# A change to a kernel

A Trainium2 kernel in Tile. Each change is traced through the code before it is run; then its result is given, and at the end why.

## The inputs

From the reference program:

~~~python
D_MODEL = 1024
BATCH = 1
SEQ = 256
DEPTH = 2
HEAD_DIM = 64
MOBA_HEADS = 8
MOBA_BLOCK = 256
MOBA_TOPK = 3
SB_HEADS = 8
MLA_HEADS = 8
MLA_Q_LORA = 256
MLA_KV_LORA = 128
MLA_NOPE = 64
MLA_ROPE = 32
MLA_V = 64
MLA_QK = MLA_NOPE + MLA_ROPE
ROPE_THETA = 500000.0
PARTIAL_ROT = HEAD_DIM // 4
Q_BLOCK = 128
D_FF = 2816
N_BRANCH = 3
BRANCH_W = 512
N_SUB = 3
EPS = 1e-6
MOBA_W = MOBA_HEADS * HEAD_DIM
SB_W = SB_HEADS * HEAD_DIM
SPLIT_1 = 3 * MOBA_W
SPLIT_2 = SPLIT_1 + 3 * SB_W
SPLIT_3 = SPLIT_2 + MLA_Q_LORA
SPLIT_4 = SPLIT_3 + MLA_KV_LORA
SPLIT_5 = SPLIT_4 + MLA_ROPE
N_IN = SPLIT_5 + N_BRANCH * D_MODEL
kernel_name = 'hybrid_moba_stickbreak_mla_macaron'
_drawn_inputs = setup_inputs
def setup_inputs(seed: int = 0) -> dict:
    key = jax.random.key(seed)
    ks = jax.random.split(key, 20)
    f32 = jnp.float32
    nrm = lambda k, shape, fan: jax.random.normal(k, shape, f32) * fan ** -0.5
    return {
        'x': jax.random.normal(ks[0], (BATCH, SEQ, D_MODEL), f32),
        'c': jax.random.normal(ks[1], (BATCH, D_MODEL), f32),
        'ada_w': 0.2 * nrm(ks[2], (DEPTH, D_MODEL, N_SUB * 3 * D_MODEL), D_MODEL),
        'ada_b': 0.01 * jax.random.normal(ks[3], (DEPTH, N_SUB * 3 * D_MODEL), f32),
        'norm_pre': 1.0 + 0.05 * jax.random.normal(ks[4], (DEPTH, N_SUB, D_MODEL), f32),
        'norm_post': 1.0 + 0.05 * jax.random.normal(ks[5], (DEPTH, N_SUB, D_MODEL), f32),
        'ffn_w_gate': nrm(ks[6], (DEPTH, 2, D_MODEL, D_FF), D_MODEL),
        'ffn_w_up': nrm(ks[7], (DEPTH, 2, D_MODEL, D_FF), D_MODEL),
        'ffn_w_down': nrm(ks[8], (DEPTH, 2, D_FF, D_MODEL), D_FF),
        'mix_w_in': nrm(ks[9], (DEPTH, D_MODEL, N_IN), D_MODEL),
        'mix_b_gate': 0.1 * jax.random.normal(ks[10], (DEPTH, N_BRANCH, D_MODEL), f32),
        'mla_q_norm': 1.0 + 0.05 * jax.random.normal(ks[11], (DEPTH, MLA_Q_LORA), f32),
        'mla_w_uq': nrm(ks[12], (DEPTH, MLA_Q_LORA, MLA_HEADS * MLA_QK), MLA_Q_LORA),
        'mla_kv_norm': 1.0 + 0.05 * jax.random.normal(ks[13], (DEPTH, MLA_KV_LORA), f32),
        'mla_w_ukv': nrm(ks[14], (DEPTH, MLA_KV_LORA, MLA_HEADS * (MLA_NOPE + MLA_V)), MLA_KV_LORA),
        'mix_w_branch': nrm(ks[15], (DEPTH, N_BRANCH, BRANCH_W, D_MODEL), BRANCH_W),
        'mix_w_out': nrm(ks[16], (DEPTH, D_MODEL, D_MODEL), D_MODEL),
    }
def setup_inputs(seed=0):
    import zlib
    import numpy as np
    out = dict(_drawn_inputs(seed))
    spreads = {}
    factors = {'mla_q_norm': 4.768}
    for name, (base, spread) in spreads.items():
        noise = np.random.default_rng([zlib.crc32(name.encode()), seed]).standard_normal(out[name].shape)
        drawn = base * np.exp(spread * noise) if base else spread * noise
        out[name] = __import__('jax').numpy.asarray(drawn.astype(out[name].dtype))
    for name, factor in factors.items():
        out[name] = (out[name] * factor).astype(out[name].dtype)
    return out
~~~

## The kernel

This version passes the check below.

~~~python
import math
from contextlib import ExitStack
import numpy as np
import concourse.bass as bass
import concourse.tile as tile
from concourse import mybir
from concourse._compat import with_exitstack
from concourse.masks import make_identity
F32 = mybir.dt.float32
F32R = mybir.dt.float32r
BF = mybir.dt.bfloat16
AF = mybir.ActivationFunctionType
OP = mybir.AluOpType
AX = mybir.AxisListType
D = 1024
S = 256
DFF = 2816
KC = D // 128
EPS = 1e-6
NEG = -1e30
@with_exitstack
def trunk(ctx, tc, x, c, vecs, ada_w, w_gate, w_up, w_down, w_in, w_uq, w_ukv, w_branch, w_out, rope, out):
    nc = tc.nc
    depth = ada_w.shape[0]
    PSUM = bass.MemoryType.PSUM
    const = ctx.enter_context(tc.tile_pool(name="const", bufs=1))
    res = ctx.enter_context(tc.tile_pool(name="res", bufs=1))
    rawp = ctx.enter_context(tc.tile_pool(name="rawp", bufs=2))
    hip = ctx.enter_context(tc.tile_pool(name="hip", bufs=6))
    lop = ctx.enter_context(tc.tile_pool(name="lop", bufs=6))
    adap = ctx.enter_context(tc.tile_pool(name="adap", bufs=2))
    small = ctx.enter_context(tc.tile_pool(name="small", bufs=2))
    psum = ctx.enter_context(tc.tile_pool(name="psum", bufs=1, space=PSUM))
    def ps(cols=S, rows=128, kind="lin"):
        t = psum.tile([128, 512], F32, name=kind, bufs={"lin": 4, "att": 3, "sum": 1}[kind])
        return t[:rows, :cols]
    ident = const.tile([128, 128], F32, name="ident")
    make_identity(nc, ident)
    identb = const.tile([128, 128], BF, name="identb")
    nc.vector.tensor_copy(identb, ident)
    onesn = {}
    for n in (D, 256, 128):
        onesn[n] = const.tile([128, 1], F32, name=f"ones{n}")
        nc.vector.memset(onesn[n], 1.0 / n)
    epst = const.tile([128, 1], F32, name="epst")
    nc.vector.memset(epst, EPS)
    scr_stack = ExitStack()
    scr = scr_stack.enter_context(tc.tile_pool(name="scr", bufs=1))
    zf = scr.tile([128, 128], F32, name="zf")
    nc.gpsimd.memset(zf, 0.0)
    mf = scr.tile([128, 128], F32, name="mf")
    nc.gpsimd.affine_select(out=mf, in_=zf, compare_op=OP.is_ge, fill=NEG, base=0,
                            pattern=[[-1, 128]], channel_multiplier=1)
    mask_qk = const.tile([128, 128], BF, name="mask_qk")
    nc.vector.tensor_copy(mask_qk, mf)
    mf2 = scr.tile([128, 128], F32, name="mf2")
    nc.gpsimd.affine_select(out=mf2, in_=zf, compare_op=OP.is_gt, fill=NEG, base=0,
                            pattern=[[1, 128]], channel_multiplier=-1)
    mask_kq = const.tile([128, 128], BF, name="mask_kq")
    nc.vector.tensor_copy(mask_kq, mf2)
    negones = const.tile([128, 128], F32, name="negones")
    nc.gpsimd.memset(negones, -1.0)
    negtri = const.tile([128, 128], F32, name="negtri")
    nc.gpsimd.affine_select(out=negtri, in_=negones, compare_op=OP.is_ge, fill=0.0, base=0,
                            pattern=[[-1, 128]], channel_multiplier=1)
    def table_after(name, *behind):
        with ExitStack() as es:
            for ins in behind:
                es.enter_context(tc.issue_after(ins.ins))
            nc.scalar.preload_act_table_set(name)
    LOG_EXP = "natural_log_exp_and_others"
    SQRT = "sqrt_and_others"
    nvec = [depth * 24, depth * 72, depth * 24, depth * 24, depth * 2, depth]
    vt = const.tile([128, sum(nvec)], F32, name="vecs")
    gpre, adab, gpost, bgate, qng, kvng = [vt[:, sum(nvec[:i]):sum(nvec[:i + 1])] for i in range(len(nvec))]
    adab = adab.rearrange("p (l n) -> p l n", l=depth)
    ropet = const.tile([128, 4, S], F32, name="ropet")
    xTt = res.tile([128, KC, S], F32, name="xT")
    xT = [xTt[:, k, :] for k in range(KC)]
    cb = const.tile([128, D], F32, name="cb")
    crow = scr.tile([1, D], F32, name="crow")
    one = scr.tile([1, 128], F32, name="one")
    nc.vector.memset(one, 1.0)
    nc.sync.dma_start(crow, c)
    for k in range(0, KC, 2):
        nc.sync.dma_start(xTt[:, k:k + 2, :], x[:, k:k + 2, :])
    nc.sync.dma_start(vt, vecs)
    for i in range(0, D, 512):
        p = ps(512)
        nc.tensor.matmul(p, one, crow[:, i:i + 512], start=True, stop=True)
        silu = nc.scalar.activation(cb[:, i:i + 512], p, AF.Silu)
    table_after(SQRT, silu)
    scr_stack.close()
    modc = const.tile([128, depth, 9, KC], F32, name="modc")
    def ada_dot(raw, l, i, k):
        nc.vector.scalar_tensor_tensor(raw, raw, 1.0, cb, op0=OP.mult, op1=OP.mult, accum_out=modc[:, l, i, k:k + 1])
    ada_todo = [(l, i, k) for l in range(depth) for i in range(9) for k in range(KC)][2 * KC:]
    ada_pos = [0]
    anchor = []
    def ada_until(l, s, part):
        n = min(24 * (3 * l + s) + int(24 * part), len(ada_todo))
        while ada_pos[0] < n:
            al, i, k = ada_todo[ada_pos[0]]
            raw = adap.tile([128, D], F32, name="ada")
            nc.sync.dma_start(raw, ada_w[al, i * D + k * 128:i * D + k * 128 + 128, :])
            with tc.issue_after(anchor[-1].ins):
                ada_dot(raw, al, i, k)
            if k == KC - 1:
                nc.vector.tensor_add(modc[:, al, i, :], modc[:, al, i, :], adab[:, al, i * KC:i * KC + KC])
            ada_pos[0] += 1
    hold = []
    def wsplit(src, kc, ncols, into=None, raws=None):
        step = max(1, min(kc, 1024 // ncols))
        src = src.rearrange("(k p) n -> p k n", p=128)
        if raws is None:
            raw = rawp.tile([128, kc, ncols], F32, name="raw")
            nc.sync.dma_start(raw, src)
            raws = [raw[:, a:min(kc, a + step), :] for a in range(0, kc, step)]
        else:
            for i, raw in enumerate(raws):
                nc.sync.dma_start(raw, src[:, i * step:(i + 1) * step, :])
        parts = []
        for a in range(0, kc, step):
            b = min(kc, a + step)
            if into is None:
                hi = hip.tile([128, b - a, ncols], F32R, name="whi")
                lo = lop.tile([128, b - a, ncols], F32R, name="wlo")
            else:
                hi, lo = [t[:, a:b, :] for t in into]
            with ExitStack() as es:
                for ins in hold:
                    es.enter_context(tc.issue_after(ins.ins))
                nc.scalar.copy(hi, raws[a // step])
                nc.vector.tensor_sub(lo, raws[a // step], hi.bitcast(F32))
            parts.append((hi, lo))
        return lambda i, k, cols=slice(None): parts[k // step][i][:, k % step, cols]
    def mm3(o, whi, wlo, ahi, alo, start, stop):
        nc.tensor.matmul(o, whi, ahi, start=start, stop=False)
        nc.tensor.matmul(o, whi, alo, start=False, stop=False)
        nc.tensor.matmul(o, wlo, ahi, start=False, stop=stop)
    def lin(o, w, wk, cols, act, ak, nk, start, stop):
        for k in range(nk):
            mm3(o, w(0, wk + k, cols), w(1, wk + k, cols), act(0, ak + k), act(1, ak + k),
                start and k == 0, stop and k == nk - 1)
    def mean_of(sqs, n, ahead=False, kind="sum"):
        t = ps(512, kind=kind)
        st = t[:, 0:2]
        for i, sq in enumerate(sqs):
            with tc.high_priority(offset=2000 if ahead and i == len(sqs) - 1 else 0):
                for h in range(2):
                    nc.tensor.matmul(st[:, h:h + 1], sq[:, h * 128:(h + 1) * 128], onesn[n],
                                     start=(i == 0 and h == 0), stop=(i == len(sqs) - 1), skip_group_check=True)
        return t
    def rstd_from(t, ahead=False):
        st = t[:, 0:2]
        with tc.high_priority(offset=2000 if ahead else 0):
            rs = small.tile([128, 2], F32, name="rs")
            ins = nc.scalar.activation(rs, st, AF.Sqrt, bias=epst)
            nc.vector.reciprocal(rs, rs)
            bc = t[:, 256:512]
            for h in range(2):
                nc.tensor.matmul(bc[:, h * 128:(h + 1) * 128], rs[:, h:h + 1].to_broadcast([128, 128]), ident,
                                 start=True, stop=True, skip_group_check=True)
        return bc, ins
    def rstd_of(sqs, n, ahead=False):
        return rstd_from(mean_of(sqs, n, ahead), ahead)
    def sum_sq(acc, src, first):
        if first:
            nc.scalar.activation(acc, src, AF.Square)
        else:
            sq = small.tile([128, S], F32, name="sq")
            nc.scalar.activation(sq, src, AF.Square)
            anchor[:] = [nc.vector.tensor_add(acc, acc, sq)]
    hTt = [res.tile([128, KC, S + 2], F32R, name=f"h{i}") for i in range(2)]
    hT = [[t[:, k, :] for k in range(KC)] for t in hTt]
    hact = lambda i, k: hT[i][k][:, :S]
    yT = res.tile([128, KC, S], F32, name="yT")
    sqp = res.tile([128, S], F32, name="sqp")
    sqx = res.tile([128, S], F32, name="sqx")
    sqm = res.tile([128, S], F32, name="sqm")
    sql = res.tile([128, S], F32, name="sql")
    def scale_col(l, s, acol, ks=slice(0, KC)):
        nc.vector.scalar_tensor_tensor(acol[:, ks], modc[:, l, 3 * s + 1, ks],
                                       1.0, gpre[:, (3 * l + s) * 8:(3 * l + s) * 8 + 8][:, ks], op0=OP.add, op1=OP.mult)
    def modulated(l, s, k, acol, rp):
        hi, lo = [t[k] for t in hT]
        t = small.tile([128, S], F32, name="pn", bufs=4)
        nc.vector.scalar_tensor_tensor(t, xT[k], acol[:, k:k + 1], rp, op0=OP.mult, op1=OP.mult)
        b = modc[:, l, 3 * s, k:k + 1]
        nc.scalar.activation(hi[:, :S], t, AF.Identity, bias=b)
        anchor[:] = [nc.vector.scalar_tensor_tensor(lo[:, :S], t, b, hi[:, :S].bitcast(F32),
                                                    op0=OP.add, op1=OP.subtract)]
    def enter(l, s, res_w, first):
        acol = small.tile([128, KC], F32, name="acol")
        scale_col(l, s, acol)
        ax, ay = small.tile([128, S], F32, name="sq"), sqx
        with tc.high_priority(offset=2000):
            nc.vector.tensor_scalar(ax, xT[0], acol[:, 0:1], None, op0=OP.mult)
            nc.vector.tensor_scalar(ay, yT[:, 0, :], acol[:, 0:1], None, op0=OP.mult)
        rs, _ = rstd_of([sqp, sqm, sql], D, True)
        bb = modc[:, l, 3 * s, :][:, :, None].to_broadcast([128, KC, 2])
        hi, lo = [t[:, :, S:S + 2] for t in hTt]
        nc.vector.tensor_copy(hi, bb)
        nc.vector.tensor_sub(lo, bb, hi.bitcast(F32))
        done = []
        for k in range(KC):
            hi, lo = hT[0][k], hT[1][k]
            with tc.high_priority(offset=2000):
                if k == 0:
                    nc.vector.tensor_mul(ay, ay, rs)
                    head = nc.vector.tensor_add(hi[:, :S], ay, ax)
                with tc.issue_after(head.ins) if k < 2 else ExitStack():
                    nc.vector.tensor_mul(yT[:, k, :], yT[:, k, :], rs)
                nc.vector.tensor_add(xT[k], xT[k], yT[:, k, :])
                if k > 0:
                    hold[:] = [nc.scalar.activation(hi[:, :S], xT[k], AF.Copy, scale=acol[:, k:k + 1])]
                last = nc.vector.scalar_tensor_tensor(lo[:, :S], xT[k], acol[:, k:k + 1], hi[:, :S].bitcast(F32),
                                               op0=OP.mult, op1=OP.subtract)
                sum_sq(sqx, xT[k], k == 0)
            order = [(t, i, j) for i, j in ((0, 0), (1, 0), (0, 1)) for t in first]
            for (p, w, cols), i, j in (order if k < KC - 1 else sorted(order, key=lambda o: first.index(o[0]))):
                done.append(nc.tensor.matmul(p, w(i, k, cols), (hi, lo)[j], start=(k == 0 and i == j == 0),
                                             stop=(k == KC - 1 and j == 1)))
        hold.append(last)
        with tc.high_priority(offset=2000):
            with tc.issue_after(done[96].ins):
                t = mean_of([sqx], D, True)
            bc, _ = rstd_from(t, True)
            rp = small.tile([128, S], F32, name="rpre", bufs=1)
            nc.scalar.copy(rp, bc)
        def finish(ks=slice(0, KC)):
            with tc.high_priority(offset=2000):
                for k in range(KC)[ks]:
                    modulated(l, s, k, acol, bc)
        return rp, finish
    def shift_col(p, scale=1.0):
        b = small.tile([128, 1], F32, name="shift", bufs=8)
        nc.vector.tensor_scalar(b, p[:, S:S + 1], scale, None, op0=OP.mult)
        return b
    def post_col(l, s, res_w):
        g = small.tile([128, KC], F32, name="gcol")
        nc.vector.scalar_tensor_tensor(g, modc[:, l, 3 * s + 2, :], 1.0,
                                       gpost[:, (3 * l + s) * 8:(3 * l + s) * 8 + 8], op0=OP.add, op1=OP.mult)
        if res_w != 1.0:
            nc.vector.tensor_scalar(g, g, res_w, None, op0=OP.mult)
        return g
    def out_tile(n, p, g):
        if n < KC - 1:
            if n < KC - 2:
                sum_sq(sqp, p, n == 0)
            else:
                nc.scalar.activation(sqm, p, AF.Square)
            nc.scalar.activation(yT[:, n, :], p, AF.Copy, scale=g[:, n:n + 1])
        else:
            nc.scalar.activation(sql, p, AF.Square)
            nc.vector.tensor_scalar(yT[:, n, :], p, g[:, n:n + 1], None, op0=OP.mult)
    NF = DFF // 128
    def ffn(l, f, s, res_w, opening=None, ahead=None):
        with ExitStack() as es:
            midp = es.enter_context(tc.tile_pool(name="mid", bufs=1))
            ftmp = es.enter_context(tc.tile_pool(name="ftmp", bufs=2))
            if opening is None:
                wdp = es.enter_context(tc.tile_pool(name="wdp", bufs=1))
            mid = [[midp.tile([128, S], F32R, name=f"mid{i}_{n}") for n in range(NF)] for i in range(2)]
            sg = {}
            last_silu = [None]
            def evac(src, n, p, r=None):
                if src == 0:
                    sg[n] = ftmp.tile([128, S], F32, name="sg", bufs=4) if r is None else yT[:, n, :]
                    if r is None:
                        last_silu[0] = nc.scalar.activation(sg[n], p[:, :S], AF.Silu)
                    else:
                        with tc.high_priority(offset=2000 if n < 3 else 0):
                            nc.vector.tensor_mul(sg[n], p[:, :S], r)
                            b = shift_col(p)
                        nc.scalar.activation(sg[n], sg[n], AF.Silu, bias=b)
                else:
                    m = ftmp.tile([128, S], F32, name="m")
                    if r is None:
                        nc.vector.tensor_mul(m, p[:, :S], sg[n])
                    else:
                        nc.vector.tensor_mul(m, p[:, :S], r)
                        nc.vector.scalar_tensor_tensor(m, m, shift_col(p), sg[n], op0=OP.add, op1=OP.mult)
                    nc.scalar.copy(mid[0][n], m)
                    anchor[:] = [nc.vector.tensor_sub(mid[1][n], m, mid[0][n].bitcast(F32))]
            W = (w_gate[l, f], w_up[l, f])
            ws = {(0, 0): ahead} if ahead else {}
            def weights(src, n):
                g, j = divmod(n - n0, 2)
                if (src, g) not in ws:
                    c0 = (n0 + 2 * g) * 128
                    ws[src, g] = wsplit(W[src][:, c0:min(c0 + 256, DFF)], KC, min(256, DFF - c0))
                return ws[src, g], slice(j * 128, j * 128 + 128)
            n0 = NO if opening else 0
            todo = [(src, n) for g in range(n0, NF, 2) for src in (0, 1) for n in range(g, min(g + 2, NF))]
            if opening is None:
                todo = ([(0, n) for n in range(6)] + [(1, n) for n in range(6)] + todo[12:])
                first = [(ps(S + 2, kind="lin" if i < 4 else "att"),) + weights(*t) for i, t in enumerate(todo[:6])]
                rp, finish = enter(l, s, res_w, first)
                evac(*todo[0], first[0][0], rp)
                finish()
                for i in range(1, 6):
                    evac(*todo[i], first[i][0], rp)
                todo = todo[6:]
            else:
                opening(W, evac)
            for i, (src, n) in enumerate(todo):
                ada_until(l, s, 0.9 * i / len(todo))
                p = ps()
                w, cols = weights(src, n)
                lin(p, w, 0, cols, hact, 0, KC, True, True)
                evac(src, n, p)
            table_after(SQRT, last_silu[0])
            mact = lambda i, k: mid[i][k]
            gc = post_col(l, s, 0.5)
            if opening is not None:
                wdp = es.enter_context(tc.tile_pool(name="wdp", bufs=1))
            for g in range(D // 256):
                pp = [ps(), ps()]
                for k0 in range(0, NF, 8):
                    kc = min(8, NF - k0)
                    w = wsplit(w_down[l, f][k0 * 128:(k0 + kc) * 128, g * 256:(g + 1) * 256], kc, 256,
                               [wdp.tile([128, kc, 256], F32R, name=f"wd{k0}_{i}") for i in range(2)] if g == 3 and k0 else None)
                    for j in range(2):
                        lin(pp[j], w, 0, slice(j * 128, (j + 1) * 128), mact, k0, kc, k0 == 0, k0 + kc == NF)
                for j in range(2):
                    out_tile(2 * g + j, pp[j], gc)
                ada_until(l, s, 1)
    def mixer(l, s, res_w):
        with ExitStack() as es:
            mp = es.enter_context(tc.tile_pool(name="mix", bufs=1))
            at = es.enter_context(tc.tile_pool(name="att", bufs=2))
            R = slice(64, 96)
            swap16 = [(i ^ 16) for i in range(32)]
            swap8 = [(i ^ 8) if i < 16 else i for i in range(32)]
            def win(c0, ncols):
                return wsplit(w_in[l][:, c0:c0 + ncols], KC, ncols)
            def rope_parts(xa, sh, shape, part, tab, mask):
                nc.vector.stream_shuffle(sh, xa, mask)
                C = ropet[part, tab, :]
                Sn = ropet[part, tab + 1, :]
                if len(shape) == 3:
                    C = C[:, None, :].to_broadcast(shape)
                    Sn = Sn[:, None, :].to_broadcast(shape)
                nc.vector.tensor_mul(sh, sh, Sn)
                nc.vector.tensor_mul(xa, xa, C)
            def rope_apply(xa, sh, shape, part, tab, mask):
                rope_parts(xa, sh, shape, part, tab, mask)
                nc.vector.tensor_add(xa, xa, sh)
            def sub_norm(src, nk, gcol, name):
                sq = small.tile([128, S], F32, name="sqs")
                for k in range(nk):
                    sum_sq(sq, src[:, k, :], k == 0)
                t = mean_of([sq], nk * 128, kind="att")
                yield
                rs, ins = rstd_from(t)
                hi = mp.tile([128, nk, S], F32R, name=name + "hi")
                lo = mp.tile([128, nk, S], F32R, name=name + "lo")
                for k in range(nk):
                    nc.vector.scalar_tensor_tensor(src[:, k, :], src[:, k, :], gcol[:, k:k + 1], rs,
                                                   op0=OP.mult, op1=OP.mult)
                    nc.scalar.copy(hi[:, k, :], src[:, k, :])
                    nc.vector.tensor_sub(lo[:, k, :], src[:, k, :], hi[:, k, :].bitcast(F32))
                yield (lambda i, k: (hi, lo)[i][:, k, :]), ins
            cols = [slice(0, 128), slice(128, 256)]
            def chunk_pieces(dst, c0, scale, done=0):
                ws = {}
                def piece(n):
                    if n // 2 not in ws:
                        ws[n // 2] = win(c0 + (n // 2) * 256, 256)
                    p = ps()
                    lin(p, ws[n // 2], 0, cols[n % 2], hact, 0, KC, True, True)
                    nc.scalar.activation(dst[:, n, :], p, AF.Copy, scale=scale)
                return [(2.6, lambda n=n: piece(n)) for n in range(done, 4)]
            def token_pieces(dst, c0):
                ws = {}
                def piece(g, t):
                    if g not in ws:
                        ws[g] = win(c0 + g * 256, 256)
                    w = ws[g]
                    p = ps()
                    ts = cols[t]
                    for k in range(KC):
                        mm3(p, hT[0][k][:, ts], hT[1][k][:, ts], w(0, k), w(1, k), k == 0, k == KC - 1)
                    nc.scalar.copy(dst[:, t, g * 256:(g + 1) * 256], p)
                return [(2.6, lambda g=g, t=t: piece(g, t)) for g in range(2) for t in range(2)]
            def gate_pieces(n, name, box):
                ws = {}
                def piece(m):
                    if m == 0:
                        box["g"] = mp.tile([128, 8, S], F32, name=name)
                    if m // 2 not in ws:
                        ws[m // 2] = win(3488 + n * D + (m // 2) * 256, 256)
                    p = ps()
                    lin(p, ws[m // 2], 0, cols[m % 2], hact, 0, KC, True, True)
                    b = 24 * l + 8 * n + m
                    nc.scalar.activation(box["g"][:, m, :], p, AF.Identity, bias=bgate[:, b:b + 1])
                    if m == KC - 1:
                        box["sig"] = nc.scalar.activation(box["g"], box["g"], AF.Sigmoid)
                        if n != 2:
                            table_after(LOG_EXP, box["sig"])
                return [(2.6, lambda m=m: piece(m)) for m in range(KC)]
            def branch_pieces(n, y, box, done=None):
                ws = {}
                def piece(m):
                    if m // 4 not in ws:
                        ws[m // 4] = wsplit(w_branch[l, n][:, (m // 4) * 512:(m // 4) * 512 + 512], 4, 512)
                    p = ps()
                    lin(p, ws[m // 4], 0, slice((m % 4) * 128, (m % 4) * 128 + 128), y["act"], 0, 4, True, True)
                    nc.vector.tensor_mul(box["g"][:, m, :], p, box["g"][:, m, :])
                    if done is not None:
                        done(m)
                return [(1.3, lambda m=m: piece(m)) for m in range(KC)]
            def weighted(y, po, wT, v, h):
                hd = slice(h * 64, h * 64 + 64)
                nc.tensor.matmul(y[po:po + 64, :], v[:, 0, hd], wT[:, 0:S], start=True, stop=False,
                                 skip_group_check=True)
                nc.tensor.matmul(y[po:po + 64, 128:S], v[:, 1, hd], wT[:, S:S + 128], start=False, stop=True,
                                 skip_group_check=True)
            def softmax_head(q, k):
                sc = ps(384, kind="att")
                nc.tensor.matmul(sc[:, 0:128], q[:, 0:128], k[:, 0:128], start=True, stop=False)
                nc.tensor.matmul(sc[:, 0:128], identb, mask_qk, start=False, stop=True)
                nc.tensor.matmul(sc[:, 128:384], q[:, 128:256], k[:, 0:256], start=True, stop=False,
                                 skip_group_check=True)
                nc.tensor.matmul(sc[:, 256:384], identb, mask_qk, start=False, stop=True, skip_group_check=True)
                nm = at.tile([128, 2], F32, name="nm", bufs=3)
                sm = at.tile([128, 2], F32, name="sm", bufs=3)
                P = at.tile([128, 384], F32, name="P", bufs=3)
                for t, cs in ((0, slice(0, 128)), (1, slice(128, 384))):
                    nc.vector.reduce_max(nm[:, t:t + 1], sc[:, cs], axis=AX.X, negate=True)
                    last_exp[0] = nc.scalar.activation(P[:, cs], sc[:, cs], AF.Exp, bias=nm[:, t:t + 1],
                                                       accum_out=sm[:, t:t + 1])
                r = at.tile([128, 2], F32, name="r", bufs=3)
                nc.vector.reciprocal(r, sm)
                for t, cs in ((0, slice(0, 128)), (1, slice(128, 384))):
                    anchor[:] = [nc.vector.tensor_scalar(P[:, cs], P[:, cs], r[:, t:t + 1], None, op0=OP.mult)]
                yield
                pt = ps(384, kind="att")
                for i in range(3):
                    nc.tensor.transpose(pt[:, i * 128:(i + 1) * 128], P[:, i * 128:(i + 1) * 128], ident)
                wT = at.tile([128, 384], F32, name="wT")
                nc.scalar.copy(wT, pt)
                yield wT
            def stick_head(q, k):
                z = ps(384, kind="att")
                nc.tensor.matmul(z[:, 0:256], k[:, 0:128], q[:, 0:256], start=True, stop=False,
                                 skip_group_check=True)
                nc.tensor.matmul(z[:, 256:384], k[:, 128:256], q[:, 128:256], start=False, stop=False,
                                 skip_group_check=True)
                nc.tensor.matmul(z[:, 0:128], identb, mask_kq, start=False, stop=False, skip_group_check=True)
                nc.tensor.matmul(z[:, 256:384], identb, mask_kq, start=False, stop=False, skip_group_check=True)
                e = at.tile([128, 384], F32, name="P", bufs=3)
                nc.scalar.activation(e, z, AF.Abs)
                nc.scalar.activation(e, e, AF.Exp, scale=-1.0)
                nc.scalar.activation(e, e, AF.Ln, bias=1.0)
                anchor[:] = [nc.vector.scalar_tensor_tensor(e, z, 0.0, e, op0=OP.max, op1=OP.add)]
                yield
                nc.tensor.matmul(z[:, 0:256], negtri, e[:, 0:256], start=False, stop=False, skip_group_check=True)
                nc.tensor.matmul(z[:, 128:256], negones, e[:, 256:384], start=False, stop=False,
                                 skip_group_check=True)
                nc.tensor.matmul(z[:, 256:384], negtri, e[:, 256:384], start=False, stop=True,
                                 skip_group_check=True)
                wT = at.tile([128, 384], F32, name="wT")
                nc.scalar.activation(wT, z, AF.Exp)
                yield wT
            last_exp = [None]
            def attend(fn, q, k, v, box, fill, lag):
                hi = mp.tile([128, 4, S], F32R, name="ybhi", bufs=2)
                lo = mp.tile([128, 4, S], F32R, name="yblo", bufs=2)
                box["act"] = lambda i, k: (hi, lo)[i][:, k, :]
                gens, wts, ys = {}, {}, {}
                NS = 9 + lag
                done, spent, total = 0, 0.0, sum(w for w, _ in fill)
                for t in range(NS):
                    h = t - lag - 1
                    if h >= 0:
                        if h % 2 == 0:
                            ys[h // 2] = ps(S, kind="sum")
                        y = ys[h // 2]
                        weighted(y, 64 * (h % 2), wts.pop(h), v, h)
                        if h % 2:
                            nc.scalar.copy(hi[:, h // 2, :], y)
                            nc.vector.tensor_sub(lo[:, h // 2, :], y, hi[:, h // 2, :].bitcast(F32))
                    if 0 <= t - lag < 8:
                        wts[t - lag] = next(gens.pop(t - lag))
                    if t < 8:
                        gens[t] = fn(q(t), k(t))
                        next(gens[t])
                    while done < len(fill) and (spent < total * (t + 1) / NS or t == NS - 1):
                        spent += fill[done][0]
                        fill[done][1]()
                        done += 1
                        progress()
            steps = [0]
            def progress():
                steps[0] += 1
                if steps[0] % 2 == 0:
                    ada_until(l, s, min(1.0, max(0, steps[0] - 14) / 54))
            wb = [win(1536 + 256 * i, 256) for i in range(3)]
            first = [(ps(S + 2, kind="lin" if i < 4 else "att"), wb[i // 2], cols[i % 2]) for i in range(6)]
            rp, finish = enter(l, s, res_w, first)
            qkb = mp.tile([128, 8, S], F32, name="km")
            vb = mp.tile([128, 2, 512], F32, name="vm")
            qka = mp.tile([128, 8, S], F32, name="qk")
            va = mp.tile([128, 2, 512], F32, name="v")
            def evac_first(i):
                p, dst, scale = first[i][0], qkb[:, i, :], 0.125 if i < 4 else 1.0
                with tc.high_priority(offset=2000 if i < 2 else 0):
                    nc.vector.tensor_mul(dst, p[:, :S], rp)
                    nc.scalar.activation(dst, dst, AF.Identity, bias=shift_col(p, scale), scale=scale)
            evac_first(0)
            finish(slice(0, 4))
            evac_first(1)
            finish(slice(4, 8))
            for i in range(2, 6):
                evac_first(i)
            for _, piece in chunk_pieces(qkb[:, 4:8], 2048, 1.0, 2):
                piece()
            cq, ckv, kr = yT[:, 0:2, :], yT[:, 2:3, :], yT[:, 3, :]
            wq, wk = win(3072, 256), win(3328, 160)
            for w, cs, dst in ((wq, cols[0], cq[:, 0, :]), (wq, cols[1], cq[:, 1, :]), (wk, cols[0], ckv[:, 0, :]),
                               (wk, slice(64, 160), kr[:96])):
                p = ps(S, dst.shape[0])
                lin(p, w, 0, cs, hact, 0, KC, True, True)
                nc.scalar.copy(dst, p)
            norms = []
            for i, (_, piece) in enumerate(token_pieces(vb, 2560)):
                piece()
                if i == 1:
                    norms = [sub_norm(cq, 2, qng[:, 2 * l:2 * l + 2], "cqn"),
                             sub_norm(ckv, 1, kvng[:, l:l + 1], "ckn")]
                    for n in norms:
                        next(n)
            (cqn, i0), (ckn, i1) = [next(n) for n in norms]
            table_after(LOG_EXP, i0, i1)
            krs = mp.tile([128, 4, S], F32, name="sh")[R, 0, :]
            rope_apply(kr[R], krs, [32, S], R, 2, swap16)
            krot = mp.tile([128, S], F32, name="krot")
            nc.vector.tensor_copy(krot[R], kr[R])
            def rope_half(qk, a):
                sh = mp.tile([128, 4, S], F32, name="sh")
                rope_apply(qk[:, 4 * a:4 * a + 4, :], sh, [128, 4, S], slice(0, 128), 0, swap8)
            qm, km, vm = yT, qkb, vb
            def up_pieces():
                ws = {}
                def w_of(name):
                    if name not in ws:
                        ws[name] = wsplit(w_uq[l], 2, 768) if name == "q" else wsplit(w_ukv[l], 1, 1024)
                    return ws[name]
                def q_up(h):
                    p = ps()
                    lin(p, w_of("q"), 0, slice(64 * h, 64 * h + 128), cqn, 0, 2, True, True)
                    for j in range(2):
                        nc.scalar.activation(qm[:64, h + j, :], p[64 * j:64 * j + 64], AF.Copy, scale=96 ** -0.5)
                def q_rot(a):
                    p = ps()
                    lin(p, w_of("q"), 0, slice(512 + 128 * a, 640 + 128 * a), cqn, 0, 2, True, True)
                    nc.scalar.activation(rot[:, a, :], p, AF.Copy, scale=96 ** -0.5)
                    if a == 1:
                        sh = mp.tile([128, 4, S], F32, name="sh")[:, 0:2, :]
                        rope_parts(rot, sh, [128, 2, S], slice(0, 128), 2, swap16)
                        for j in range(4):
                            part = slice(32 * j, 32 * j + 32)
                            nc.vector.tensor_add(qm[R].rearrange("p (a j) s -> p a j s", j=4)[:, :, j, :],
                                                 rot[part], sh[part])
                def k_up(h):
                    if h == 0:
                        nc.vector.tensor_copy(km[R], krot[R][:, None, :].to_broadcast([32, 8, S]))
                    p = ps()
                    lin(p, w_of("k"), 0, slice(64 * h, 64 * h + 128), ckn, 0, 1, True, True)
                    for j in range(2):
                        nc.scalar.copy(km[:64, h + j, :], p[64 * j:64 * j + 64])
                def v_up(t):
                    w = w_of("k")
                    vv = [w(i, 0, slice(512, 1024)) for i in range(2)]
                    p = ps(512)
                    mm3(p, ckn(0, 0)[:, cols[t]], ckn(1, 0)[:, cols[t]], vv[0], vv[1], True, True)
                    nc.scalar.copy(vm[:, t, :], p)
                rot = mp.tile([128, 2, S], F32, name="rot")
                return ([(0.65, lambda a=a: q_rot(a)) for a in range(2)]
                        + [(0.65, lambda h=h: q_up(h)) for h in range(0, 8, 2)]
                        + [(0.33, lambda h=h: k_up(h)) for h in range(0, 8, 2)]
                        + [(0.65, lambda t=t: v_up(t)) for t in range(2)])
            def of64(qk, c0):
                return lambda h: qk[64 * (h % 2):64 * (h % 2) + 64, c0 + h // 2, :]
            ga, gb, gc = {}, {}, {}
            yc, ya, yb = {}, {}, {}
            qa_p = chunk_pieces(qka[:, 0:4], 0, 0.125)
            ka_p = chunk_pieces(qka[:, 4:8], 512, 1.0)
            ropes = [(0, lambda a=a: rope_half(qka, a)) for a in range(2)]
            attend(stick_head, of64(qkb, 0), of64(qkb, 4), vb, yb,
                   qa_p + ka_p + ropes[:1] + token_pieces(va, 1024) + ropes[1:], 1)
            def add_a(m):
                nc.vector.tensor_add(gb["g"][:, m, :], gb["g"][:, m, :], ga["g"][:, m, :])
            attend(softmax_head, of64(qka, 0), of64(qka, 4), va, ya,
                   up_pieces() + gate_pieces(1, "ga", gb) + branch_pieces(1, yb, gb), 2)
            attend(softmax_head, lambda h: qm[:96, h, :], lambda h: km[:96, h, :], vm, yc,
                   gate_pieces(0, "gb", ga) + branch_pieces(0, ya, ga, add_a) + gate_pieces(2, "gb", gc), 2)
            table_after(SQRT, last_exp[0], gc["sig"])
            def add_c(m):
                g = gc["g"][:, m, :]
                nc.vector.tensor_add(g, g, gb["g"][:, m, :])
                nc.scalar.copy(hT[0][m][:, :S], g)
                nc.vector.tensor_sub(hT[1][m][:, :S], g, hT[0][m][:, :S].bitcast(F32))
            for _, piece in branch_pieces(2, yc, gc, add_c):
                piece()
            ada_until(l, s, 1)
            gcol = post_col(l, s, 1.0)
            for g in range(4):
                if g == 2:
                    ahead = wsplit(w_gate[l, 1][:, :256], KC, 256, raws=[mp.tile([128, 4, 256], F32, name=n) for n in ("v", "vm")])
                w = wsplit(w_out[l][:, g * 256:(g + 1) * 256], KC, 256,
                           [mp.tile([128, KC, 256], F32R, name=n) for n in (("ga", "gb"), ("km", "qk"))[g - 2]]
                           if g > 1 else None)
                pp = [ps(), ps()]
                for k0, nk in ((0, KC - 1), (KC - 1, 1)) if g == 0 else ((0, KC),):
                    for j in range(2):
                        lin(pp[j], w, k0, cols[j], hact, k0, nk, k0 == 0, k0 + nk == KC)
                for j in range(2):
                    out_tile(2 * g + j, pp[j], gcol)
                ada_until(l, s, 1)
        return ahead
    NO = 6
    def open_ada(k, pool):
        raw = pool.tile([128, 2, D], F32, name="oada", bufs=3)
        nc.sync.dma_start(raw, ada_w[0].rearrange("(i k p) n -> p k i n", p=128, k=KC)[:, k, 0:2, :])
        for i in range(2):
            ada_dot(raw[:, i, :], 0, i, k)
        nc.vector.tensor_add(modc[:, 0, 0:2, k], modc[:, 0, 0:2, k],
                             adab[:, 0].rearrange("p (i k) -> p i k", k=KC)[:, 0:2, k])
    def opening(W, evac):
        with tc.tile_pool(name="open", bufs=2) as op:
            with tc.high_priority(offset=2000):
                for k in range(0, KC, 2):
                    sq = yT[:, k:k + 2, :]
                    if k < 4:
                        nc.vector.tensor_mul(sq, xTt[:, k:k + 2, :], xTt[:, k:k + 2, :])
                    else:
                        nc.scalar.activation(sq, xTt[:, k:k + 2, :], AF.Square)
                    if k > 0:
                        nc.vector.tensor_add(yT[:, 0:2, :], yT[:, 0:2, :], sq)
                nc.vector.tensor_add(yT[:, 0, :], yT[:, 0, :], yT[:, 1, :])
                bc, _ = rstd_of([yT[:, 0, :]], D)
                rp = small.tile([128, S], F32, name="rpre", bufs=1)
                nc.scalar.copy(rp, bc)
            acol = small.tile([128, KC], F32, name="acol")
            banks = [ps(512, kind="lin" if j < 4 else "att") for j in range(NO)]
            def load(k):
                raw = rawp.tile([128, 2, NO * 128], F32, name="raw")
                for a in range(2):
                    nc.sync.dma_start(raw[:, a, :], W[a][k * 128:(k + 1) * 128, :NO * 128])
                parts = []
                for a in range(2):
                    hi = hip.tile([128, NO * 128], F32R, name="whi")
                    lo = lop.tile([128, NO * 128], F32R, name="wlo")
                    nc.scalar.copy(hi, raw[:, a, :])
                    nc.vector.tensor_sub(lo, raw[:, a, :], hi.bitcast(F32))
                    parts.append((hi, lo))
                return parts
            open_ada(0, op)
            parts = load(0)
            for k in range(KC):
                if k + 1 < KC:
                    ahead = load(k + 1)
                    open_ada(k + 1, op)
                with tc.high_priority(offset=2000 if k == 0 else 0):
                    scale_col(0, 0, acol, slice(k, k + 1))
                    modulated(0, 0, k, acol, rp)
                for j in range(NO):
                    for a in range(2):
                        o = banks[j][:, a * 256:(a + 1) * 256]
                        whi, wlo = [t[:, j * 128:(j + 1) * 128] for t in parts[a]]
                        last = k == KC - 1 and a == 1
                        for i, (wt, act) in enumerate(((whi, 0), (whi, 1), (wlo, 0))):
                            nc.tensor.matmul(o, wt, hact(act, k), start=(k == 0 and a == 0 and i == 0),
                                             stop=(last and i == 2), skip_group_check=True)
                parts = ahead
        nc.sync.dma_start(ropet, rope.rearrange("r p s -> p r s"))
        for j in range(NO):
            evac(0, j, banks[j][:, :256])
            evac(1, j, banks[j][:, 256:])
    for l in range(depth):
        ffn(l, 0, 0, 0.5, opening if l == 0 else None)
        ahead = mixer(l, 1, 0.5)
        ffn(l, 1, 2, 1.0, ahead=ahead)
    rs, _ = rstd_of([sqp, sqm, sql], D)
    for k in range(0, KC, 2):
        for j in range(k, k + 2):
            nc.vector.tensor_mul(yT[:, j, :], yT[:, j, :], rs)
            nc.vector.tensor_add(xT[j], xT[j], yT[:, j, :])
        nc.sync.dma_start(out[:, k:k + 2, :], xTt[:, k:k + 2, :])
def _rope_tables():
    def table(n_rot):
        inv = np.power(np.float32(500000.0), -np.arange(0, n_rot, 2, dtype=np.float32) / np.float32(n_rot))
        ang = np.arange(S, dtype=np.float32)[:, None] * inv[None, :].astype(np.float32)
        return np.cos(ang).T.astype(np.float32), np.sin(ang).T.astype(np.float32)
    r = np.zeros((4, 128, S), np.float32)
    r[0] = 1.0
    c, s = table(16)
    for h in (0, 64):
        r[0, h:h + 8] = c
        r[0, h + 8:h + 16] = c
        r[1, h:h + 8] = -s
        r[1, h + 8:h + 16] = s
    c, s = table(32)
    for h in range(0, 128, 32):
        r[2, h:h + 16] = c
        r[2, h + 16:h + 32] = c
        r[3, h:h + 16] = -s
        r[3, h + 16:h + 32] = s
    return r
def _layout(inp):
    def columns(a):
        return np.asarray(a).reshape(-1, 128)
    depth = inp['ada_w'].shape[0]
    x = np.asarray(inp['x']).reshape(S, KC, 128).transpose(2, 1, 0)
    vecs = np.concatenate([columns(inp[n]) for n in ('norm_pre', 'ada_b', 'norm_post', 'mix_b_gate',
                                                     'mla_q_norm', 'mla_kv_norm')]).T
    uq = np.asarray(inp['mla_w_uq']).reshape(depth, 256, 8, 96)
    ukv = np.asarray(inp['mla_w_ukv']).reshape(depth, 128, 8, 128)
    def parts(w):
        return np.concatenate([w[..., :64].reshape(depth, w.shape[1], -1), w[..., 64:].reshape(depth, w.shape[1], -1)],
                              axis=2)
    arrays = {'x': x, 'c': inp['c'], 'vecs': vecs, 'ada_w': np.asarray(inp['ada_w']).transpose(0, 2, 1)}
    for n in ('ffn_w_gate', 'ffn_w_up', 'ffn_w_down', 'mix_w_in'):
        arrays[n] = inp[n]
    arrays['mla_w_uq'], arrays['mla_w_ukv'] = parts(uq), parts(ukv)
    for n in ('mix_w_branch', 'mix_w_out'):
        arrays[n] = inp[n]
    arrays['rope'] = _rope_tables()
    return {n: np.ascontiguousarray(a) for n, a in arrays.items()}
def kernel(**inputs):
    import concourse.bacc as _bacc
    from concourse.bass_utils import run_bass_kernel_spmd as _run
    nc = _bacc.Bacc("TRN2", target_bir_lowering=False, num_devices=1)
    arrays, args = {}, []
    for name, a in _layout(inputs).items():
        arrays[f"in_{name}_dram"] = a
        args.append(nc.dram_tensor(f"in_{name}_dram", a.shape, mybir.dt.from_np(a.dtype), kind="ExternalInput").ap())
    args.append(nc.dram_tensor("out_0_dram", (128, KC, S), F32, kind="ExternalOutput").ap())
    with tile.TileContext(nc) as tc:
        trunk(tc, *args)
    r = _run(nc, [arrays], core_ids=[0])
    return np.ascontiguousarray(r.results[0]["out_0_dram"].transpose(2, 1, 0)).reshape(1, S, D)
~~~

## The check

Each version is built for the chip and then run in the instruction-level simulator with its race detector on. The run must end, and the outputs must be finite and agree with the reference within bounds. A version can fail by a data race, a semaphore race, a deadlock, NaN or inf, wrong values, a read of memory that it has not written, or a refusal by the build. The simulator fills memory that was never written with NaN and refuses most reads of bytes that still belong to an earlier tile. Tile gives a tile its slot at its first write; tiles of one tag take their slots in the order in which the code first writes them, while other ready work may be reordered; a deadlock over slots is found when the kernel is built. The race detector takes semaphore waits and drains, with what follows from them, as order. Queue order serves between TensorE's matmuls and transposes, except in the row-tile case below; on another engine it does not order a compute instruction's write after an earlier compute instruction's read, whatever the distance. It also counts as data races, when nothing orders them, two engines on one PSUM bank and 32-partition quadrant, reads included; two matmuls from different row tiles of one tiling mode into one bank and quadrant; and two Pool instructions in which different Q7 cores both read or both write the same 16 partitions, the cores being counted from each operand's start partition. A wait on an engine's compute instruction covers its earlier compute instructions. Most reads of SBUF or PSUM bytes last written under another tensor's name are refused, padding included.

## Change 1, to the kernel above

~~~diff
--- before.py
+++ after.py
@@ -93,7 +93,7 @@
     scr_stack.close()
     modc = const.tile([128, depth, 9, KC], F32, name="modc")
     def ada_dot(raw, l, i, k):
-        nc.vector.scalar_tensor_tensor(raw, raw, 1.0, cb, op0=OP.mult, op1=OP.mult, accum_out=modc[:, l, i, k:k + 1])
+        return nc.vector.scalar_tensor_tensor(raw, raw, 1.0, cb, op0=OP.mult, op1=OP.mult, accum_out=modc[:, l, i, k:k + 1])
     ada_todo = [(l, i, k) for l in range(depth) for i in range(9) for k in range(KC)][2 * KC:]
     ada_pos = [0]
     anchor = []
@@ -180,7 +180,7 @@
     sqm = res.tile([128, S], F32, name="sqm")
     sql = res.tile([128, S], F32, name="sql")
     def scale_col(l, s, acol, ks=slice(0, KC)):
-        nc.vector.scalar_tensor_tensor(acol[:, ks], modc[:, l, 3 * s + 1, ks],
+        return nc.vector.scalar_tensor_tensor(acol[:, ks], modc[:, l, 3 * s + 1, ks],
                                        1.0, gpre[:, (3 * l + s) * 8:(3 * l + s) * 8 + 8][:, ks], op0=OP.add, op1=OP.mult)
     def modulated(l, s, k, acol, rp):
         hi, lo = [t[k] for t in hT]
@@ -622,13 +622,6 @@
                 ada_until(l, s, 1)
         return ahead
     NO = 6
-    def open_ada(k, pool):
-        raw = pool.tile([128, 2, D], F32, name="oada", bufs=3)
-        nc.sync.dma_start(raw, ada_w[0].rearrange("(i k p) n -> p k i n", p=128, k=KC)[:, k, 0:2, :])
-        for i in range(2):
-            ada_dot(raw[:, i, :], 0, i, k)
-        nc.vector.tensor_add(modc[:, 0, 0:2, k], modc[:, 0, 0:2, k],
-                             adab[:, 0].rearrange("p (i k) -> p i k", k=KC)[:, 0:2, k])
     def opening(W, evac):
         with tc.tile_pool(name="open", bufs=2) as op:
             with tc.high_priority(offset=2000):
@@ -646,36 +639,66 @@
                 nc.scalar.copy(rp, bc)
             acol = small.tile([128, KC], F32, name="acol")
             banks = [ps(512, kind="lin" if j < 4 else "att") for j in range(NO)]
+            bias = adab[:, 0].rearrange("p (i k) -> p i k", k=KC)
             def load(k):
+                rows = slice(k * 128, (k + 1) * 128)
+                ada = [None, None]
+                for i in (1, 0):
+                    ada[i] = op.tile([128, D], F32, name=f"oada{i}", bufs=2)
+                    nc.sync.dma_start(ada[i], ada_w[0, i * D + k * 128:i * D + k * 128 + 128, :])
                 raw = rawp.tile([128, 2, NO * 128], F32, name="raw")
                 for a in range(2):
-                    nc.sync.dma_start(raw[:, a, :], W[a][k * 128:(k + 1) * 128, :NO * 128])
-                parts = []
-                for a in range(2):
-                    hi = hip.tile([128, NO * 128], F32R, name="whi")
-                    lo = lop.tile([128, NO * 128], F32R, name="wlo")
-                    nc.scalar.copy(hi, raw[:, a, :])
-                    nc.vector.tensor_sub(lo, raw[:, a, :], hi.bitcast(F32))
-                    parts.append((hi, lo))
-                return parts
-            open_ada(0, op)
-            parts = load(0)
+                    nc.sync.dma_start(raw[:, a, :], W[a][rows, :NO * 128])
+                return ada, raw
+            chain = []
+            def queue(fn, *args, **kw):
+                with tc.issue_after(chain[-1].ins) if chain else ExitStack():
+                    chain.append(fn(*args, **kw))
+            def split(raw, a):
+                hi = hip.tile([128, NO * 128], F32R, name="whi")
+                lo = lop.tile([128, NO * 128], F32R, name="wlo")
+                nc.scalar.copy(hi, raw[:, a, :])
+                queue(nc.vector.tensor_sub, lo, raw[:, a, :], hi.bitcast(F32))
+                return hi, lo
+            def low_part(k):
+                queue(nc.vector.scalar_tensor_tensor, hT[1][k][:, :S], pn[k], modc[:, 0, 0, k:k + 1],
+                      hT[0][k][:, :S].bitcast(F32), op0=OP.add, op1=OP.subtract)
+            def products(k, which):
+                ops = [(i, j, a) for i in which for j in range(NO) for a in range(2)]
+                if k == KC - 1:
+                    ops.sort(key=lambda o: o[1:])
+                for i, j, a in ops:
+                    nc.tensor.matmul(banks[j][:, a * 256:(a + 1) * 256], parts[k][a][i == 1][:, j * 128:(j + 1) * 128],
+                                     hact(i == 2, k), start=(k == 0 and a == 0 and i == 0),
+                                     stop=(k == KC - 1 and a == 1 and i == 2), skip_group_check=True)
+            loaded = [load(k) for k in range(2)]
+            pn, parts = [], []
             for k in range(KC):
-                if k + 1 < KC:
-                    ahead = load(k + 1)
-                    open_ada(k + 1, op)
-                with tc.high_priority(offset=2000 if k == 0 else 0):
-                    scale_col(0, 0, acol, slice(k, k + 1))
-                    modulated(0, 0, k, acol, rp)
-                for j in range(NO):
-                    for a in range(2):
-                        o = banks[j][:, a * 256:(a + 1) * 256]
-                        whi, wlo = [t[:, j * 128:(j + 1) * 128] for t in parts[a]]
-                        last = k == KC - 1 and a == 1
-                        for i, (wt, act) in enumerate(((whi, 0), (whi, 1), (wlo, 0))):
-                            nc.tensor.matmul(o, wt, hact(act, k), start=(k == 0 and a == 0 and i == 0),
-                                             stop=(last and i == 2), skip_group_check=True)
-                parts = ahead
+                if 0 < k < KC - 1:
+                    loaded.append(load(k + 1))
+                ada, raw = loaded[k]
+                for i in (1, 0):
+                    queue(ada_dot, ada[i], 0, i, k)
+                if k > 0:
+                    low_part(k - 1)
+                    products(k - 1, (2,))
+                queue(nc.vector.tensor_add, modc[:, 0, 0:2, k], modc[:, 0, 0:2, k], bias[:, 0:2, k])
+                if k > 0:
+                    w = [split(raw, 0)]
+                queue(scale_col, 0, 0, acol, slice(k, k + 1))
+                if k > 0:
+                    w.append(split(raw, 1))
+                pn.append(small.tile([128, S], F32, name="pn", bufs=4))
+                queue(nc.vector.scalar_tensor_tensor, pn[k], xT[k], acol[:, k:k + 1], rp, op0=OP.mult, op1=OP.mult)
+                nc.scalar.activation(hT[0][k][:, :S], pn[k], AF.Identity, bias=modc[:, 0, 0, k:k + 1])
+                if k == 0:
+                    w = [split(raw, a) for a in range(2)]
+                parts.append(w)
+                if k < KC - 1:
+                    products(k, (0, 1))
+            low_part(KC - 1)
+            products(KC - 1, (0, 1, 2))
+            anchor[:] = chain[-1:]
         nc.sync.dma_start(ropet, rope.rearrange("r p s -> p r s"))
         for j in range(NO):
             evac(0, j, banks[j][:, :256])
~~~

### Trace

**Step 1. The hunks.**
- `ada_dot` and `scale_col` now return their instruction. No operand changes.
- `open_ada` is removed. It held the tag `oada` (bufs=3, `[128, 2, D]`), the two dots and the bias add.
- `opening` adds `bias`, a new `load` with tags `oada1` and `oada0` (bufs=2 each, `[128, D]`) plus `raw`, and the list `chain` with `queue`.
- It also adds `split` (tags `whi`, `wlo`), `low_part` (writes `hT[1]`), and `products` (six PSUM banks).
- The k loop is rewritten with one-trip lookback, direct `pn` tiles (tag `pn`, bufs=4) replace `modulated`, and `anchor` is set at the end.

**Step 2. Return values.** `queue` does `chain.append(fn(*args, **kw))` and then reads `chain[-1].ins`. A `None` there would fail at the next call. The queued functions are `ada_dot` and `scale_col` (both now `return nc.vector...`) and direct `nc.vector` calls. The kernel already reads `.ins` from `tensor_add`, `tensor_sub` and `scalar_tensor_tensor` through `anchor` and `hold`. The first call finds `chain` empty and takes `ExitStack()`. Other callers of `scale_col` and `ada_dot` ignore the value.

**Step 3. Space.** The old pool held 3 × 8 KiB = 24 KiB per partition. The new one holds 2 tags × 2 × 4 KiB = 16 KiB. `pn`, `raw`, `whi` and `wlo` keep their tags and buffer counts, and none asks for a larger tile than before. The footprint shrinks.

**Step 4. Which rows are loaded?** Old: `"(i k p) n -> p k i n"`, slice `[:, k, 0:2, :]`, so the row is i·1024 + k·128 + p. New: `i * D + k * 128` for 128 rows. For i=1, k=7 that is 1920 to 2047 both ways. `ada_todo` still starts at `[2 * KC:]`, so entries i=0 and 1 of layer 0 are written only here. The dots run for k = 0..7 and both i, before `tensor_add` on `modc[:, 0, 0:2, k]`. No column is missed.

**Step 5. Index of `loaded`.** It starts with k=0 and 1. The guard `0 < k < KC - 1` appends k+1: trip 1 appends 2, and trip 6 appends 7. Trips 0 and 7 append nothing. `loaded[k]` therefore exists on every trip.

**Step 6. Slots of `oada*` and `raw`.** Two tiles of each tag are live after the initial loads. Trip 1 issues `load(2)`, which needs the slots of k=0. Their readers, the dots and both `split` calls of trip 0, were already traced, and none waits on load 2. In trip 6, `load(7)` needs the slots of k=5, read in trip 5. No cycle exists.

**Step 7. Slots of `whi` and `wlo`.** Each trip takes two of six. `whi` of k-1 now lives longer, until `products(k - 1, (2,))` in trip k. On trip 3, tiles 6 and 7 need the slots of k=0. Their last readers are in `products(0, (2,))`, which depends on `low_part(0)`, queued in trip 1. In the vector chain that precedes trip 3's subtractions. `wlo` of k=0 is last read by `products(0, (0, 1))`, emitted in trip 0. Could trip 7 block? It needs the slots of k=4, and `products(4, (2,))` follows `low_part(4)` in trip 5. It cannot.

**Step 8. The chain against other engines.** In trip k the vector order is dot 1, dot 0, `low_part(k-1)`, bias add, subtraction a=0, scale, subtraction a=1, `pn`. `low_part(k-1)` needs the Identity activation of k-1, which needs `pn[k-1]` and the bias add of k-1, all earlier in the chain. The subtractions need the scalar copies of trip k, which need only `raw` and a slot. `pn[0]` needs `rp`, whose vector work (squares, adds, reciprocal) is outside the chain and depends on nothing in it. Every edge points from an earlier traced instruction to a later one.

**Step 9. `pn` slots.** `pn[k]` is read by the Identity activation in trip k and by `low_part(k)` in trip k+1. With four buffers, `pn[4]` takes the slot of `pn[0]`, whose last read was queued in trip 1. `pn[7]` takes that of `pn[3]`, last read in trip 4. The list keeps old handles but reads only index k-1. No stale tile is read.

**Step 10. Operand selection in `products`.** `parts[k][a][i == 1]` gives hi for i=0 and 2, and lo for i=1. `hact(i == 2, k)` gives the low activation only for i=2. The three terms are hi·hi, lo·hi and hi·lo, the same set as before. Column ranges `j * 128` and bank halves `a * 256` also match.

**Step 11. Start flags.** In trip 0, `products(0, (0, 1))` emits i=0 for j=0..5, with a=0 then a=1. The start is on a=0, i=0 in each bank. The Trainium skill says on its PSUM page that `first_mm` clears the bits of the whole 2 KiB bank in the quadrants it writes, so the start must precede the a=1 write in that bank. It does: a=0 comes before a=1 for each j, the second half overwrites on clear bits, and no second start follows. The remaining hazard is reordering by Tile. Its page says that two TensorE instructions on one bank get queue order, and all of them span the full 128 rows, so no row tiles differ.

**Step 12. Stop and the last trip.** At k=7, `products(6, (2,))` runs in the trip, then `low_part(7)` and `products(7, (0, 1, 2))`. Sorting by `o[1:]` is stable, so each bank runs a=0 with i=0,1,2 and then a=1 with i=0,1,2. The stop falls on the final matmul of the bank. Each bank and half gets 8 × 3 products, and trip 7 skips the `(0, 1)` call, so nothing is counted twice. `evac` then reads after the last writer.

**Step 13. Values and first writes.** `pn[k]` is `xT[k] * acol[k] * rp`; the hi part adds `modc[:, 0, 0, k]` after the bias add; the low part is (pn + b) − hi. These are the formulas of `modulated`. `hT[1][k]` is written by `low_part(k)` before any i=2 read. Columns S and S+1 of `hT` are not read here, since `hact` cuts at S. Every vector operand starts at partition 0 in SBUF, so the quadrant warning on the VectorE page does not apply.

**Step 14. Orders across reads and writes.** The chain's edges carry no synchronisation, so they cannot stand for data order. Data dependencies (dot to add, add to scale, scale to `pn`, activation to `low_part`) are between traced tiles, for which Tile emits the semaphores. `anchor[:] = chain[-1:]` names `low_part(7)`, a vector instruction. `evac(1, j, ...)` replaces it before the first `ada_until`.

**Step 15. Weighing.** No fault remains. The riskiest new access is the delayed i=2 read of `whi` and `hT[1][k-1]`, one trip later. `low_part(k - 1)` just above `products(k - 1, (2,))` and the six `whi` slots close it. The residual risk is an unseen scheduling refusal from the long chain. The forecast is a pass.

Verdict before the run: it passes the check (chance of passing: 90 in 100).

### Result

The version passed the check.

## Why change 1 passed

A near version read memory that it had not written, or went out of bounds:

~~~text
RuntimeError: Attempt to read data for sbuf tensor h1_138 (id: 27) accessed memory that's uninitialized
~~~

From that version to this one (the hunks that bear on the fault; 2 others are left out):

~~~diff
--- before.py
+++ after.py
@@ -664,6 +664,14 @@
                 queue(nc.vector.scalar_tensor_tensor, hT[1][k][:, :S], pn[k], modc[:, 0, 0, k:k + 1],
                       hT[0][k][:, :S].bitcast(F32), op0=OP.add, op1=OP.subtract)
+            def products(k, which):
+                ops = [(i, j, a) for i in which for j in range(NO) for a in range(2)]
+                if k == KC - 1:
+                    ops.sort(key=lambda o: o[1:])
+                for i, j, a in ops:
+                    nc.tensor.matmul(banks[j][:, a * 256:(a + 1) * 256], parts[k][a][i == 1][:, j * 128:(j + 1) * 128],
+                                     hact(i == 2, k), start=(k == 0 and a == 0 and i == 0),
+                                     stop=(k == KC - 1 and a == 1 and i == 2), skip_group_check=True)
             loaded = [load(k) for k in range(2)]
-            pn = []
+            pn, parts = [], []
             for k in range(KC):
                 if 0 < k < KC - 1:
@@ -674,25 +682,21 @@
                 if k > 0:
                     low_part(k - 1)
+                    products(k - 1, (2,))
                 queue(nc.vector.tensor_add, modc[:, 0, 0:2, k], modc[:, 0, 0:2, k], bias[:, 0:2, k])
                 if k > 0:
-                    parts = [split(raw, 0)]
+                    w = [split(raw, 0)]
                 queue(scale_col, 0, 0, acol, slice(k, k + 1))
                 if k > 0:
-                    parts.append(split(raw, 1))
+                    w.append(split(raw, 1))
                 pn.append(small.tile([128, S], F32, name="pn", bufs=4))
                 queue(nc.vector.scalar_tensor_tensor, pn[k], xT[k], acol[:, k:k + 1], rp, op0=OP.mult, op1=OP.mult)
-                hi, lo = [t[k][:, :S] for t in hT]
-                nc.scalar.activation(hi, pn[k], AF.Identity, bias=modc[:, 0, 0, k:k + 1])
+                nc.scalar.activation(hT[0][k][:, :S], pn[k], AF.Identity, bias=modc[:, 0, 0, k:k + 1])
                 if k == 0:
-                    parts = [split(raw, a) for a in range(2)]
-                if k == KC - 1:
-                    low_part(k)
-                ops = [(i, j, a) for i in range(3) for j in range(NO) for a in range(2)]
-                if k == KC - 1:
-                    ops.sort(key=lambda o: o[1:])
-                for i, j, a in ops:
-                    nc.tensor.matmul(banks[j][:, a * 256:(a + 1) * 256], parts[a][i == 1][:, j * 128:(j + 1) * 128],
-                                     (hi, hi, lo)[i], start=(k == 0 and a == 0 and i == 0),
-                                     stop=(k == KC - 1 and a == 1 and i == 2), skip_group_check=True)
+                    w = [split(raw, a) for a in range(2)]
+                parts.append(w)
+                if k < KC - 1:
+                    products(k, (0, 1))
+            low_part(KC - 1)
+            products(KC - 1, (0, 1, 2))
             anchor[:] = chain[-1:]
         nc.sync.dma_start(ropet, rope.rearrange("r p s -> p r s"))
~~~

The most fragile place is the low activation, `hT[1][k]`. `low_part(k)` is its only writer in `opening`, and for k = 0 to 6 it is queued in trip k+1, so that the Vector queue can run the next dots first. Trip k therefore may issue only products that do not read it. `products(k, (0, 1))` obeys: `hact(i == 2, k)` picks `hT[0]` for both terms. `products(k - 1, (2,))`, the only reader in `opening` of low parts 0 to 6, stands directly after `low_part(k - 1)`. After the loop `low_part(KC - 1)` precedes `products(KC - 1, (0, 1, 2))`.

The near version emitted all three terms inside trip k, with `(hi, hi, lo)[i]`, while only `k == KC - 1` got its `low_part(k)` in time. Trips 0 to 6 read `lo` before the code wrote it. Tile orders accesses as they are traced, so the later write was no source for the earlier read. The message names `h1_138`, and `name=f"h{i}"` makes that `hT[1]`. It does not name the matmul; likely it is the first i=2 one of trip 0.

The rule, that a read must follow its write in the traced code, comes from the code and the message.

On a chip. No chip run of this version is shown, and a pass in the simulator leaves that open.

The trace in hindsight. The forecast was right. Step 13 decided it: "`hT[1][k]` is written by `low_part(k)` before any i=2 read". The near version's message bears on exactly that order. Step 7 closes the slot question that the delay opens: six `whi` slots, two per trip.

Step 9 is false where it says "reads only index k-1". Trip k also writes `pn[k]` and reads it in the Identity activation, and `low_part(KC - 1)` reads `pn[7]`. Its slot counts hold: `pn[4]` follows `pn[0]`, `pn[7]` follows `pn[3]`. Step 8's vector order holds for trips 1 to 7 alone: trip 0 queues no low part, and its two subtractions come after `pn[0]`.

Step 15's "unseen scheduling refusal" was a guess, and the pass settles it: the build accepted the chain.

To carry over. When a producer is moved to the next loop trip, list every reader of its output and check that each is emitted after it, on the first and last trips as well, then recount the slots of tiles whose life grew by a trip.
